# A change to a kernel

A Trainium2 kernel in raw Bass. Each change is traced through the code before it is run; then its result is given, and at the end why.

## The inputs

From the reference program:

~~~python
D_MODEL = 1024
BATCH = 1
SEQ = 256
DEPTH = 2
HEAD_DIM = 64
ROPE_DIM = HEAD_DIM // 4
ROPE_THETA = 500000.0
NORM_EPS = 1e-6
NEG_INF = -1e30
FORCE_SCORE = 1e6
NSA_HEADS = 8
NSA_KV_GROUPS = 2
NSA_HPG = NSA_HEADS // NSA_KV_GROUPS
CMP_LEN = 32
CMP_STRIDE = 16
SLC_BLOCK = 64
SLC_TOPK = 16
WINDOW = 512
FOX_HEADS = 8
Q_BLOCK = 128
SLC_SUB = 32
NSA_Q = NSA_HEADS * HEAD_DIM
NSA_KV = NSA_KV_GROUPS * HEAD_DIM
NSA_GATES = 3 * NSA_HEADS
FOX_W = FOX_HEADS * HEAD_DIM
A_SPLITS = (NSA_Q, NSA_KV, NSA_KV, NSA_KV, NSA_KV, NSA_KV, NSA_KV, NSA_GATES, FOX_W, FOX_W, FOX_W, FOX_HEADS)
IN_A_WIDTH = sum(A_SPLITS)
MIX_A_WIDTH = NSA_Q + FOX_W
GLA_HEADS = 4
GLA_DK = D_MODEL // 2
GLA_DV = D_MODEL
GLA_DK_HEAD = GLA_DK // GLA_HEADS
GLA_DV_HEAD = GLA_DV // GLA_HEADS
GLA_RANK = 16
GLA_TAU = 16.0
GLA_CHUNK = 64
C_SPLITS = (GLA_DK, GLA_DK, GLA_DV, GLA_DV, GLA_RANK)
IN_C_WIDTH = sum(C_SPLITS)
D_FF = ((8 * D_MODEL // 3 + 127) // 128) * 128
N_EXPERTS = 8
TOP_K = 2
~~~

The reference program's inputs, by name, type and shape:

~~~text
x: float32 [1, 256, 1024]
a_norm: float32 [1, 1024]
a_w_in: float32 [1, 1024, 2848]
a_q_norm: float32 [1, 64]
a_k_norm: float32 [1, 64]
a_pe_k: float32 [1, 32, 64]
a_pe_v: float32 [1, 32, 64]
a_cmp_k_w1: float32 [1, 2048, 64]
a_cmp_k_w2: float32 [1, 64, 64]
a_cmp_v_w1: float32 [1, 2048, 64]
a_cmp_v_w2: float32 [1, 64, 64]
a_gate_bias: float32 [1, 24]
a_fox_q_norm: float32 [1, 64]
a_fox_k_norm: float32 [1, 64]
a_fox_f_bias: float32 [1, 8]
a_w_out: float32 [1, 1024, 1024]
f_norm: float32 [1, 1024]
f_w_gate: float32 [1, 1024, 2816]
f_w_up: float32 [1, 1024, 2816]
f_w_down: float32 [1, 2816, 1024]
c_norm: float32 [1, 1024]
c_w_in: float32 [1, 1024, 3088]
c_w_a2: float32 [1, 16, 512]
c_b_a: float32 [1, 512]
c_o_norm: float32 [1, 256]
c_w_out: float32 [1, 1024, 1024]
m_norm: float32 [1, 1024]
m_router: float32 [1, 1024, 8]
m_w_gate: float32 [1, 8, 1024, 2816]
m_w_up: float32 [1, 8, 1024, 2816]
m_w_down: float32 [1, 8, 2816, 1024]
~~~

## The kernel

This version passes the check below. Parts that the changes do not touch are left out, as marked.

~~~python
from contextlib import ExitStack
import concourse.bass as bass
import numpy as np
from concourse import mybir
F32 = mybir.dt.float32
F32R = mybir.dt.float32r
BF16 = mybir.dt.bfloat16
I32 = mybir.dt.int32
U32 = mybir.dt.uint32
ALU = mybir.AluOpType
ACT = mybir.ActivationFunctionType
AX = mybir.AxisListType
P = 128
SEQ, DM = 256, 1024
NT = SEQ // P
NK = DM // P
HD = 64
NH = 8
# ... lines 19 to 23 left out
CH = 256
NCH = DFF // CH
BLK = 512
UB = 4
RAW = 6
SPLIT = 3
NE = 8
CAP = 128
SCATTER, TURN, GATHER = 2, 4, 6
OVER_ROUNDS = 3
GH = 4
NLEV = 7
RING = 3
A_IN_CG, C_IN_CG = 6, 6
U_A_IN = 0
U_A_OUT = U_A_IN + A_IN_CG * NK // UB
U_FFN = U_A_OUT + 2 * NK // UB
CHUNK_UNITS = (NK + 4) // UB
U_C_IN = U_FFN + NCH * CHUNK_UNITS
U_C_OUT = U_C_IN + C_IN_CG * NK // UB
U_MOE = U_C_OUT + 2 * NK // UB
EXP_UNITS = NCH * CHUNK_UNITS
U_END = U_MOE + NE * EXP_UNITS
W_END = U_END + 6
EXP_ORDER = [0, 1, 3, 4] + [3 * c + i for c in range(2, NCH) for i in (0, 1, 2)] + [3 * NCH + 2, 3 * NCH + 5]
HOLES = (U_MOE + 2, U_MOE + 4, U_END - 2, U_END - 2, U_END - 1, U_END - 1)
FRONT_WIDTH = {1: 288}
C_ID, C_TRI, C_ONES, C_IOTA, C_LEV = 0, 128, 256, 384, 512
C_ROPE = C_LEV + 64 * (NLEV - 1)
C_CROPE = C_ROPE + NT * 32
C_CBIAS = C_CROPE + 32
C_CMASK = C_CBIAS + NT * 16
C_HMASK = C_CMASK + NT * 16
C_REP = C_HMASK + 8
C_FOLD = C_REP + 2 * P
C_END = C_FOLD + NE
R_QN, R_KN, R_FQ, R_FK, R_ON, R_GB, R_FB = 0, 64, 128, 192, 256, 258, 282
R_NORM = 290
R_BA = R_NORM + 4 * NK
R_ROUTER = R_BA + GH
R_A1 = R_ROUTER + NK * NE
R_PE = R_A1 + NK * 16
R_END = R_PE + 2 * 16
def constants():
    c = np.zeros((P, C_END), np.float32)
    i = np.arange(P)
    c[:, C_ID:C_ID + P] = np.eye(P)
    c[:, C_TRI:C_TRI + P] = i[:, None] <= i[None, :]
    c[:, C_ONES:C_ONES + P] = 1.0
    c[:, C_IOTA:C_IOTA + P] = i[None, :]
    for l in range(NLEV - 1):
        w = 1 << l
        late = i[i // w % 2 == 1]
        c[:, C_LEV + 64 * l:C_LEV + 64 * (l + 1)] = i[:, None] // w == late[None, :] // w - 1
    inv = np.float32(500000.0) ** (-np.arange(0, 16, 2, dtype=np.float32) / np.float32(16))
    def rope(pos):
        ang = pos.astype(np.float32)[:, None] * inv[None, :].astype(np.float32)
        co, si = np.cos(ang), np.sin(ang)
        return np.concatenate([co, co, -si, si], axis=1).astype(np.float32)
    for t in range(NT):
        c[:, C_ROPE + 32 * t:C_ROPE + 32 * (t + 1)] = rope(t * P + i)
    ends = np.arange(NCMP) * 16 + 31
    c[0:NCMP, C_CROPE:C_CROPE + 32] = rope(ends)
    c[NCMP:2 * NCMP, C_CROPE:C_CROPE + 32] = rope(ends)
    for t in range(NT):
        seen = (ends[None, :] <= (t * P + i)[:, None])
        c[:, C_CBIAS + 16 * t:C_CBIAS + 16 * t + NCMP] = np.where(seen, 0.0, NEG)
        c[:, C_CMASK + 16 * t:C_CMASK + 16 * t + NCMP] = seen
    c[:, C_HMASK:C_HMASK + 8] = i[:, None] // 16 == np.arange(8)[None, :]
    c[:, C_FOLD:C_FOLD + NE] = i[:, None] % NE == np.arange(NE)[None, :]
    for g in range(NG):
        rep = (i[:, None] == i[None, :] % 16) & (i[None, :] // 64 == g) & (i[:, None] < NCMP)
        c[:, C_REP + g * P:C_REP + (g + 1) * P] = rep
# ... lines 97 to 109 stand in the diff
    with ctx:
        def sb(name, shape, dt=F32):
            return ctx.enter_context(nc.sbuf_tensor(name, shape, dt))
        def sem(name):
            return ctx.enter_context(nc.semaphore(name))
        raw = sb("raw", [P, RAW, UB, BLK])
        whi = sb("whi", [P, SPLIT, UB, BLK], F32R)
        wlo = sb("wlo", [P, SPLIT, UB, BLK], F32R)
        x = sb("x", [P, NT, DM])
        hn = sb("hn", [P, NT, DM])
        hT_hi = sb("hT_hi", [P, NK, SEQ], F32R)
# ... lines 121 to 127 stand in the diff
        ss = sb("ss", [P, NT])
        rstd = sb("rstd", [P, NT])
        mhalf = sb("mhalf", [P, 32])
        esc = sb("esc", [P, 2, 512])
        oss = sb("oss", [P, NT * GH])
        ors = sb("ors", [P, NT * GH])
        mxi = sb("mxi", [P, 2, 8], U32)
        ovi = sb("ovi", [1, 4], I32)
        ctx.enter_context(nc.sbuf_tensor("line_pad", [P, 8], F32))
        arena_ctx = ExitStack()
        arena = arena_ctx.enter_context(nc.sbuf_tensor("arena", [P, ARENA], F32))
        class Carve:
            def __init__(self):
                self.at = 0
            def __call__(self, n, dt=F32):
                a = arena[:, self.at:self.at + n]
                self.at += n
                assert self.at <= ARENA, self.at
                return a
        sw_router = sw[:, 0:128].rearrange("p (k w n) -> p k w n", k=NK, w=2)
        sw_a1 = sw[:, 128:384].rearrange("p (k w n) -> p k w n", k=NK, w=2)
        small_weights = [(sw_router, sml[:, R_ROUTER:R_ROUTER + NK * NE].rearrange("p (k n) -> p k n", k=NK)),
                         (sw_a1, sml[:, R_A1:R_A1 + NK * 16].rearrange("p (k n) -> p k n", k=NK))]
        ident = cst[:, C_ID:C_ID + P]
# ... lines 152 to 158 stand in the diff
        proj4 = front.rearrange("p (c t n) -> p c t n", c=A_IN_CG, t=NT)
        proj = [proj4[:, i, :, :] for i in (5, 0, 2, 3, 4, 1)]
        qT = c0(NH * SEQ).rearrange("p (h n) -> p h n", h=NH)
        keyT = c0(4 * SEQ).rearrange("p (h n) -> p h n", h=4)
        fqT = front[:, 2048:4096].rearrange("p (h n) -> p h n", h=NH)
        fkT = front[:, 4096:6144].rearrange("p (h n) -> p h n", h=NH)
        scr0 = c0.at
        cw1 = c0(2 * 16 * HD).rearrange("p (v j d) -> p v j d", v=2, j=16)
        cw2 = c0(2 * HD).rearrange("p (v d) -> p v d", v=2)
        kc2 = esc[:, :, :].rearrange("p b n -> p (b n)").rearrange("p (v g n) -> p v g n", v=2, g=NG)
        blkT = c0(2 * 16 * 30).rearrange("p (v j g n) -> p v j g n", v=2, j=16, g=NG)
        assert c0.at - scr0 >= 2560
        pbuf = arena[:, scr0:scr0 + 1024].rearrange("p (b n) -> p b n", b=2)
        ptb = arena[:, scr0 + 1024:scr0 + 2048].rearrange("p (b n) -> p b n", b=2)
        tmpo = arena[:, scr0 + 2048:scr0 + 2560]
        sq = hn[:, :, :].rearrange("p t n -> p (t n)")
        faug = arena[:, scr0:scr0 + 2 * NT * NH * 66].rearrange("p (w t h n) -> p w t h n", w=2, t=NT, h=NH)
        hss = c0(6 * 32).rearrange("p (w n) -> p w n", w=6)
        hrs = c0(6 * 32).rearrange("p (w n) -> p w n", w=6)
        rA = c0(256)
        rB = c0(256)
        gel = c0(4 * 64).rearrange("p (w n) -> p w n", w=4)
        kcm = c0(4 * 64).rearrange("p (w n) -> p w n", w=4)
        kcmpT = c0(32)
        vcmp = c0(2 * 64).rearrange("p (g d) -> p g d", g=2)
        vbd = c0(512)
        fz = c0(5 * 16).rearrange("p (w n) -> p w n", w=5)
        gat = c0(48)
        sc = c0(2 * 128).rearrange("p (t n) -> p t n", t=2)
        mc = c0(16)
        sumc = c0(16)
        facc = c0(16)
        pcT = c0(256).rearrange("p (t n) -> p t n", t=2)
        negm = c0(6 * 8).rearrange("p (s h) -> p s h", s=6)
        sums = c0(6 * 8).rearrange("p (s h) -> p s h", s=6)
        fac = c0(6 * 8).rearrange("p (s h) -> p s h", s=6)
        oacc = hn
        cg_ = Carve()
        gq = cg_(NT * 512).rearrange("p (t n) -> p t n", t=NT)
        gk = cg_(NT * 512).rearrange("p (t n) -> p t n", t=NT)
        ga = cg_(NT * 512)
        q1 = cg_(NT * 512)
        ring = cg_(RING * 2 * NT * 512).rearrange("p (i w n) -> p i w n", i=RING, w=2)
        tot_all = cg_(NT * 512)
        att = cg_(NT * 512).rearrange("p (t n) -> p t n", t=NT)
        gr = cg_(NT * DM).rearrange("p (t n) -> p t n", t=NT)
        a1T = cg_(SEQ)
        gv = hn
        roots, root_diag = esc[:, 0, 0:SEQ], esc[:, 1, 0:SEQ]
        gz, ge = ring[:, 0, 0, :], ring[:, 0, 1, :]
        gm = ring[:, 1, :, :]
        qfar, kfar, far = gq[:, 0, :], gq[:, 1, :], q1[:, 0:512]
        flat_q, flat_k = gq.rearrange("p t n -> p (t n)"), gk.rearrange("p t n -> p (t n)")
        def level_q(l):
            return q1 if l == 0 else ring[:, (l - 1) % RING, 0, :]
        def level_k(l):
            return flat_k if l == 0 else ring[:, (l - 1) % RING, 1, :]
        def total(l):
            return ga if l == 0 else tot_all[:, 1024 - (2048 >> l):1024 - (1024 >> l)]
        def block_of(a_, l, odd):
            w = 1 << l
            return a_.rearrange("p (b o w) -> p b o w", o=2, w=w)[:, :, odd, :]
        def totals(l, odd):
            return total(l).rearrange("p (b o) -> p b o", o=2)[:, :, odd:odd + 1].to_broadcast([P, 512 >> l, 1 << l])
        arena_ctx.close()
        sg = sb("sg", [P, 2, CH])
        hact = sb("hact", [P, 2, CH])
        h2_hi = sb("h2_hi", [P, 2, CH], F32R)
        h2_lo = sb("h2_lo", [P, 2, CH], F32R)
        hn_hi = sb("hn_hi", [P, NT, DM], F32R)
        hn_lo = sb("hn_lo", [P, NT, DM], F32R)
        y_hi = sb("y_hi", [P, DM], F32R)
        y_lo = sb("y_lo", [P, DM], F32R)
        disp = sb("disp", [P, NT, P], F32R)
        combT = sb("combT", [P, NT, P], F32R)
        gslot = sb("gslot", [P, 1])
        mtab = sb("mtab", [P, 400])
        tab_at = [0]
        def cf(n):
            a_ = mtab[:, tab_at[0]:tab_at[0] + n]
            tab_at[0] += n
            return a_
        lg = cf(16).rearrange("p (t n) -> p t n", t=2)
        mx = cf(16).rearrange("p (t n) -> p t n", t=2)
        idf = cf(16).rearrange("p (t n) -> p t n", t=2)
        ee = cf(2)
        w12 = cf(4).rearrange("p (t n) -> p t n", t=2)
        oh = cf(2 * 16).rearrange("p (w t n) -> p w t n", w=2, t=2)
        gate = cf(24).rearrange("p (t n) -> p t n", t=2)
        slot = cf(24).rearrange("p (t n) -> p t n", t=2)
        picked = cf(16).rearrange("p (t n) -> p t n", t=2)
        cur = cf(4).rearrange("p (w t) -> p w t", w=2)
        over = cf(2 * NE).rearrange("p (w n) -> p w n", w=2)
        osel = cf(OVER_ROUNDS * NE).rearrange("p (r n) -> p r n", r=OVER_ROUNDS)
        ovt = cf(NT * OVER_ROUNDS * NE).rearrange("p (t r n) -> p t r n", t=NT, r=OVER_ROUNDS)
        ovf = cf(4)
        NAMES = """x_in x_in1 ident_in gain_in const_in tile0 late_in w_hi w_lo units_used x_ready ss rstd root_diag roots_psum roots
            hT_psum hT_hi hT sw_hi sw_lo
            dve_chain act_chain pool_chain
            hn_lo hn_hi y_hi xg_tmp xg_hi h2_hi m_h2_hi proj kc_psum kc blk hid hid_in tanh gelu cmp2
            cmp2_sb kcmp_ss kcmp_rstd kcmp kcmpT_psum kcmpT vrep vbd head_ss head_rstd head_done gate_z
            gate_e fox_z fox_l fox_lf cum aug headT_psum headT foxT_psum foxT cmp_s cmp_d cmp_e cmp_p
            cmp_pT_psum cmp_pT cmp_o scores rowmax probs probsT_psum probsT pv o_done gu silu hact h2T_psum
            h2T a1 a1_sb z zb absz soft logd decay gla_qk gla_vr lev lev_copy lev_psum lev_taken far_sb gla_o gla_ss
            gla_rstd mixed first_rows logitsT_psum logitsT logits gap gap_exp picked rank route disp
            combT_psum combT rows_psum rows xg_psum xg cur m_silu m_hact m_h2T_psum m_h2T ysb scat out""".split()
        S = {n: sem(n) for n in NAMES}
        s_loaded = [sem(f"loaded{i}") for i in range(RAW)]
        def turned_before(g):
            return sum(NT * NK if j in GAINED else NT * 2 for j in range(g))
        def gain_col(g, k):
            return R_ON + k % 2 if g == 4 else R_NORM + NK * GAINED[g] + k
        def turned_at(g, t, k):
            return turned_before(g) + (t * NK + k + 1 if g in GAINED else t * 2 + k // 4 + 1)
        def loads_before(slot_, u):
            return len(range(slot_, u, RAW))
        att_units = []
        for br in range(3):
            for t in range(NT):
                n = 4 if t == 0 else 2
                att_units += [(br, t, h0, n) for h0 in range(0, NH, n)]
        AU = len(att_units)
        def seq_of(u):
            return att_units[u][0] * NT + att_units[u][1]
        ends_seq = [u for u in range(AU) if u == AU - 1 or seq_of(u + 1) != seq_of(u)]
        steps = [(c, t) for c in range(NCH) for t in range(NT)]
        X_MOE = 12
        def dense_g(c, half):
            return half if c == 0 else 3 * c - 1 + half
        def dense_d(c):
            return 4 + 3 * c if c < NCH - 1 else EXP_UNITS - 1
        def pos_g(c, half, fresh):
            return (2 * c if fresh and c < 2 else 3 * c - 2) + half
        def pos_d(c, drain):
            return EXP_UNITS - NCH + c if drain and c >= NCH - 2 else 3 * c + 6
        def loads_main(e, base, pos):
            return e * (16 * EXP_UNITS // RAW) + 16 * ((base + pos) // RAW + 1)
        def loads_over(e, pos):
            sl = (U_END + pos) % RAW
            per_round = len(range(pos % RAW, EXP_UNITS, RAW))
            return (e - NE) * (16 * per_round) + 16 * (loads_before(sl, U_END) + pos // RAW + 1)
        block = ctx.enter_context(nc.Block())
        @block.sync
        def _(sp):
            def fetch(u):
                hole = sum(u >= at for at in HOLES)
                sp.dma_start(raw[:, u % RAW, :, :], w_d[u + hole, :, :].rearrange("p (b n) -> p b n", b=UB))\
                  .then_inc(s_loaded[u % RAW], 16)
            sp.dma_start(x[:, 0, :], x_d[0:P, :]).then_inc(S["x_in"], 16)
            sp.dma_start(cst[:, C_ID:C_ID + P], const_d[:, C_ID:C_ID + P]).then_inc(S["ident_in"], 16)
            sp.dma_start(sml[:, :], small_d[:, :]).then_inc(S["gain_in"], 16)
            fetch(0)
            sp.dma_start(x[:, 1, :], x_d[P:2 * P, :]).then_inc(S["x_in1"], 16)
            fetch(1)
            sp.dma_start(cst[:, C_ID + P:C_END], const_d[:, C_ID + P:C_END]).then_inc(S["const_in"], 16)
            fetch(2)
            for dst, src in ((arena[:, scr0:scr0 + 2176], comp_d[:, :]), (msk_bits[:, :], mask_d[:, :]),
                             (wa2[:, :], wa2_d[:, :])):
                sp.dma_start(dst, src).then_inc(S["late_in"], 16)
            for u in range(3, RAW):
                fetch(u)
            def stream(first, last, hole):
                with sp.Fori(first, last) as it:
                    for s_ in range(RAW):
                        sp.wait_ge(S["w_lo"], (it - 1) * RAW + s_ + 1)
                        sp.dma_start(raw[:, s_, :, :], w_d[bass.ds(it * RAW + (s_ + hole), 1), :, :]
                                     .rearrange("a p (b n) -> p (a b) n", b=UB)).then_inc(s_loaded[s_], 16)
            def single(u):
                sp.wait_ge(S["w_lo"], u - RAW + 1)
                fetch(u)
            before, behind = (U_MOE + 2) // RAW, -(-(U_MOE + 4) // RAW)
            stream(1, before, 0)
            for u in range(before * RAW, behind * RAW):
                single(u)
            stream(behind, U_END // RAW, 2)
            for u in range(U_END // RAW * RAW, U_END):
                single(u)
            sp.wait_ge(S["route"], 1)
            n_over = sp.value_load(ovi[0:1, 0:1], min_val=0, max_val=OVER_ROUNDS)
            with sp.Fori(0, OVER_ROUNDS) as r:
                with sp.If(n_over > r):
                    who = sp.value_load(ovi[0:1, bass.ds(r + 1, 1)], min_val=0, max_val=NE - 1)
                    for i, at in enumerate(EXP_ORDER):
                        sp.wait_ge(S["w_lo"], r * EXP_UNITS + (U_END + max(0, i - RAW + 1)))
                        sl = (U_END + i) % RAW
                        sp.dma_start(raw[:, sl, :, :],
                                     w_d[bass.ds(who * EXP_UNITS + (U_MOE + at), 1), :, :]
                                     .rearrange("a p (b n) -> p (a b) n", b=UB)).then_inc(s_loaded[sl], 16)
            for t in range(NT):
                sp.wait_ge(S["x_ready"], n_over * 4 + (X_MOE + 4 * NE - 2 * (NT - 1 - t)))
                sp.dma_start(out_d[t * P:(t + 1) * P, :], x[:, t, :]).then_inc(S["out"], 16)
            sp.wait_ge(S["out"], NT * 16)
        @block.gpsimd
        def _(pool):
            chain = [0]
            def link(ins):
                chain[0] += 1
                ins.then_inc(S["pool_chain"], 1)
                pool.wait_ge(S["pool_chain"], chain[0])
            def inv_root(out, in_, width, n, done):
                r = in_.shape[0]
                link(nc.gpsimd.tensor_scalar(in_, in_, 1.0 / width, EPS, ALU.mult, ALU.add))
                nc.gpsimd.tensor_tensor(out, in_, mhalf[0:r, 0:n], ALU.pow).then_inc(S[done], 1)
            link(nc.gpsimd.memset(mhalf[:], -0.5))
# ... lines 363 to 368 stand in the diff
                inv_root(hrs[:, i, 0:n], hss[:, i, 0:n], HD, n, "head_rstd")
                if i == 1:
                    pool.wait_ge(S["kcmp_ss"], 1)
                    inv_root(hrs[0:30, 4, 0:1], hss[0:30, 4, 0:1], HD, 1, "kcmp_rstd")
            norm(1)
            norm(2)
            for t in range(NT):
                pool.wait_ge(S["gla_ss"], GH * (t + 1))
                inv_root(ors[:, t * GH:(t + 1) * GH], oss[:, t * GH:(t + 1) * GH], 256, GH, "gla_rstd")
            norm(3)
        @block.tensor
        def _(pe):
            mm = nc.tensor.matmul
            def mm3(out_, a_hi, a_lo, b_hi, b_lo, start, stop):
                mm(out_, a_hi, b_hi, start=start, stop=False)
                mm(out_, a_hi, b_lo, start=False, stop=False)
                return mm(out_, a_lo, b_hi, start=False, stop=stop)
            def transposes(src, g, t, ready):
                for half in range(2):
                    ready(half)
                    for j in range(4):
                        k = half * 4 + j
                        last = nc.tensor.transpose(bank[TURN_BANKS[g][t][half]][:, j * P:(j + 1) * P],
                                                   src[:, t, k * P:(k + 1) * P], ident)
                    last.then_inc(S["hT_psum"], 1)
            def turned_k(g, t, k):
                if g in GAINED or k % 4 == 0:
                    pe.wait_ge(S["hT"], turned_at(g, t, k))
            def keep_busy(n, b):
                for _ in range(n):
                    mm(bank[b][:, :], mident, msk[:, 0:512], start=True, stop=True)
            def small_products(g, parts, dst):
                for k in range(NK):
                    turned_k(g, 1, k)
                    w = parts[:, k, :, :].rearrange("p w n -> p (w n)")
                    mm(dst, w, hT_hi[:, k, :], start=(k == 0), stop=False)
                    last = mm(dst, w, hT_lo[:, k, :], start=False, stop=(k == NK - 1))
                return last
            def block_at(u0, b):
                u = u0 + b // UB
                return whi[:, u % SPLIT, b % UB, :], wlo[:, u % SPLIT, b % UB, :]
            def group(u0, cg, banks, width=BLK):
                for k in range(NK):
                    b = cg * NK + k
                    if b % UB == 0:
                        pe.wait_ge(S["w_lo"], u0 + b // UB + 1)
                    w_h, w_l = block_at(u0, b)
                    for t in range(NT):
                        last = mm3(bank[banks[t]][:, 0:width], hT_hi[:, k, t * P:(t + 1) * P],
                                   hT_lo[:, k, t * P:(t + 1) * P], w_h[:, 0:width], w_l[:, 0:width],
                                   k == 0, k == NK - 1)
                    if b % UB == UB - 1:
                        last.then_inc(S["units_used"], 1)
            def by_tile(u0, cg, banks, turn=None, hook_at=None, hook=None):
                for t in range(NT):
                    for k in range(NK):
                        b = cg * NK + k
                        if (t, k) == hook_at:
                            hook()
                        if turn is not None:
                            turned_k(turn, t, k)
                        if t == 0 and b % UB == 0:
                            pe.wait_ge(S["w_lo"], u0 + b // UB + 1)
                        w_h, w_l = block_at(u0, b)
                        last = mm3(bank[banks[t]][:, :], hT_hi[:, k, t * P:(t + 1) * P],
                                   hT_lo[:, k, t * P:(t + 1) * P], w_h, w_l, k == 0, k == NK - 1)
                        if t == NT - 1 and b % UB == UB - 1:
                            last.then_inc(S["units_used"], 1)
                    if t == 0:
                        last.then_inc(S["tile0"], 1)
            pe.wait_ge(S["ident_in"], 16)
            transposes(x, 0, 0, lambda half: pe.wait_ge(S["x_in"], 16))
            def in_group(cg):
# ... lines 442 to 462 left out
            for v in range(2):
                for j in range(16):
                    last = mm(bank[2][0:HD, v * 32:v * 32 + 30], cw1[:, v, j, :],
                              blkT[:, v, j, :, :].rearrange("p g n -> p (g n)"), start=(j == 0), stop=(j == 15))
            last.then_inc(S["hid"], 1)
            pe.wait_ge(S["head_done"], 1)
            pe.wait_ge(S["kc"], 4)
            for t in range(NT):
                for kk in range(4):
                    last = nc.tensor.transpose(bank[t][0:HD, kk * P:(kk + 1) * P],
                                               proj[0][:, t, 256 + kk * HD:256 + (kk + 1) * HD], ident)
                last.then_inc(S["headT_psum"], 1)
            in_group(3)
            pe.wait_ge(S["gelu"], 1)
            mm(bank[3][0:30, 0:HD], gel[0:HD, 3, 0:30], cw2[0:HD, 0, :], start=True, stop=True)
            for g in range(NG):
                last = mm(bank[3][0:NCMP, (g + 1) * HD:(g + 2) * HD], gel[0:HD, 3, 30 + NCMP * g:30 + NCMP * (g + 1)],
                          cw2[0:HD, 1, :], start=True, stop=True)
            last.then_inc(S["cmp2"], 1)
            in_group(4)
            pe.wait_ge(S["cmp2_sb"], 1)
            for g in range(NG):
                last = mm(bank[2][:, 0:HD], cst[0:NCMP, C_REP + g * P:C_REP + (g + 1) * P], vcmp[0:NCMP, g, :],
                          start=(g == 0), stop=(g == NG - 1))
            last.then_inc(S["vrep"], 1)
            pe.wait_ge(S["kcmp"], 1)
            nc.tensor.transpose(bank[3][0:HD, 256:286], kcm[0:30, 3, :], ident[0:30, 0:30]).then_inc(S["kcmpT_psum"], 1)
            in_group(5)
            pe.wait_ge(S["head_done"], 2)
            pe.wait_ge(S["vbd"], 1)
            pe.wait_ge(S["kcmpT"], 1)
            for i in range(4):
                t, half = i // 2, i % 2
                if i < 2:
                    pe.wait_ge(S["headT"], i + 1)
                for j in range(4):
                    h = half * 4 + j
                    last = nc.tensor.transpose(bank[i][0:HD, j * P:(j + 1) * P],
                                               proj[2][:, t, h * HD:(h + 1) * HD], ident)
                last.then_inc(S["headT_psum"], 1)
            pe.wait_ge(S["headT"], 3)
            pe.wait_ge(S["fox_lf"], 1)
            mm(bank[0][:, 0:8], tri, fz[:, 4, 0:8], start=True, stop=True)
            mm(bank[0][:, 8:16], ones, fz[:, 4, 0:8], start=True, stop=False)
            mm(bank[0][:, 8:16], tri, fz[:, 4, 8:16], start=False, stop=True).then_inc(S["cum"], 1)
            pe.wait_ge(S["proj"], 12)
            pe.wait_ge(S["headT"], 6)
            for t in range(NT):
                for h in range(NH):
                    g = h // 4
                    last = mm(bank[6][:, t * P + h * 16:t * P + h * 16 + NCMP], qT[0:HD, h, t * P:(t + 1) * P],
                              kcmpT[0:HD, g * NCMP:(g + 1) * NCMP], start=True, stop=True)
            last.then_inc(S["cmp_s"], 1)
            pe.wait_ge(S["aug"], 1)
            for i in range(8):
                w, t, half = i // 4, i // 2 % 2, i % 2
                if i % 4 == 0:
                    pe.wait_ge(S["head_done"], 3 + w)
                if i >= 4:
                    pe.wait_ge(S["foxT"], i - 3)
                for j in range(4):
                    h = half * 4 + j
                    last = nc.tensor.transpose(bank[i % 4][0:66, j * P:(j + 1) * P], faug[:, w, t, h, :], ident)
                last.then_inc(S["foxT_psum"], 1)
            pe.wait_ge(S["cmp_p"], 1)
            for t in range(NT):
                last = nc.tensor.transpose(bank[7][:, t * P:(t + 1) * P], sc[:, t, :], ident)
            last.then_inc(S["cmp_pT_psum"], 1)
            pe.wait_ge(S["cmp_pT"], 1)
            for t in range(NT):
                mm(bank[4 + t][:, :], pcT[:, t, :], vbd, start=True, stop=True).then_inc(S["cmp_o"], 1)
            def qk(u):
                br, t, h0, n = att_units[u]
                kw = (t + 1) * P
# ... lines 537 to 551 stand in the diff
                    pe.wait_ge(S["probsT"], u - 1)
                for j in range(4):
                    last = nc.tensor.transpose(bank[2 + u % 2][:, j * P:(j + 1) * P],
                                               pbuf[:, u % 2, j * P:(j + 1) * P], ident)
                last.then_inc(S["probsT_psum"], 1)
            def pv(u):
                br, t, h0, n = att_units[u]
                sq_ = seq_of(u)
                pe.wait_ge(S["probsT"], u + 1)
                if u == 0 or seq_of(u - 1) != sq_:
                    pe.wait_ge(S["o_done"], sq_ + 1)
                for j in range(n):
                    h = h0 + j
                    for kt_ in range(t + 1):
                        if br < 2:
                            v = proj[1][:, kt_, br * P + (h // 4) * HD:br * P + (h // 4 + 1) * HD]
                        else:
                            v = proj[5][:, kt_, h * HD:(h + 1) * HD]
                        m = j * (t + 1) + kt_
                        last = mm(bank[4 + sq_ % 2][:, h * HD:(h + 1) * HD], ptb[:, u % 2, m * P:(m + 1) * P], v,
# ... lines 572 to 577 stand in the diff
                if u + 2 < AU:
                    qk(u + 2)
                turn(u)
                if u >= 1:
                    pv(u - 1)
            pv(AU - 1)
            transposes(hn, 1, 0, lambda half: pe.wait_ge(S["o_done"], 7))
            by_tile(U_A_OUT, 0, A_OUT_BANKS[0], 1, (0, 4),
                    lambda: transposes(hn, 1, 1, lambda half: pe.wait_ge(S["o_done"], 8)))
            by_tile(U_A_OUT, 1, A_OUT_BANKS[1], None, (1, 2),
                    lambda: transposes(x, 2, 0, lambda half: pe.wait_ge(S["x_ready"], 1 + 2 * half)))
            def gate_up(i, half):
                c, t = steps[i]
                u = U_FFN + dense_g(c, half)
                if t == 0:
                    pe.wait_ge(S["w_lo"], u + 1)
                if half == 0 and i >= 2:
                    pe.wait_ge(S["hact"], i - 1)
                for k in range(4 * half, 4 * half + 4):
                    if i < 2:
                        turned_k(2, t, k)
                    last = mm3(bank[i % 2][:, :], hT_hi[:, k, t * P:(t + 1) * P], hT_lo[:, k, t * P:(t + 1) * P],
                               *block_at(u, k % 4), k == 0, k == NK - 1)
                if t == 1:
                    last.then_inc(S["units_used"], 1)
                elif half:
                    last.then_inc(S["gu"], 1)
            def hidden_T(i):
                pe.wait_ge(S["hact"], i + 1)
                if i:
                    pe.wait_ge(S["h2T"], i)
                for j in range(2):
                    last = nc.tensor.transpose(bank[2][:, j * P:(j + 1) * P], hact[:, i % 2, j * P:(j + 1) * P], ident)
                last.then_inc(S["h2T_psum"], 1)
            def down(i):
                c, t = steps[i]
                u = U_FFN + dense_d(c)
                if t == 0:
                    pe.wait_ge(S["w_lo"], u + 1)
                pe.wait_ge(S["h2T"], i + 1)
                for j in range(2):
                    for half in range(2):
                        last = mm3(bank[4 + 2 * t + half][:, :], h2_hi[:, i % 2, j * P:(j + 1) * P],
                                   h2_lo[:, i % 2, j * P:(j + 1) * P], *block_at(u, 2 * j + half),
                                   c == 0 and j == 0, c == NCH - 1 and j == 1)
                if t == 1:
                    last.then_inc(S["units_used"], 1)
                elif c == NCH - 1:
                    last.then_inc(S["first_rows"], 1)
            n = len(steps)
            for i in range(n):
                gate_up(i, 0)
                if i == 0:
                    transposes(x, 2, 1, lambda half: pe.wait_ge(S["x_ready"], 2 + 2 * half))
                gate_up(i, 1)
                if i >= 1:
                    hidden_T(i - 1)
                if i >= 2:
                    down(i - 2)
            hidden_T(n - 1)
            down(n - 2)
            down(n - 1)
            for t in range(NT):
                transposes(x, 3, t, lambda half: pe.wait_ge(S["x_ready"], 4 + 2 * t + half + 1))
            keep_busy(4, 5)
            pe.wait_ge(S["sw_lo"], 2)
            small_products(3, sw_a1, bank[6][0:32, 0:SEQ]).then_inc(S["a1"], 1)
            def spread_roots():
                pe.wait_ge(S["root_diag"], 1)
                for t in range(NT):
                    last = mm(bank[7][:, t * P:(t + 1) * P], ones, root_diag[:, t * P:(t + 1) * P], start=True, stop=True)
                last.then_inc(S["roots_psum"], 1)
            def decays():
                pe.wait_ge(S["a1_sb"], 1)
                for h in range(GH):
                    last = mm(bank[4 + h // 2][:, h % 2 * SEQ:(h % 2 + 1) * SEQ], wa2[:, h * P:(h + 1) * P],
# ... lines 654 to 671 left out
            def same_key():
                pe.wait_ge(S["gla_qk"], 8)
                for t in range(NT):
                    for h in range(GH):
                        c = slice(h * P, (h + 1) * P)
                        last = mm(bank[4 + t][:, c], gk[:, t, c], gq[:, t, c], start=True, stop=True)
                    last.then_inc(S["lev_psum"], 1)
            def level(l):
# ... lines 680 to 685 left out
                for m in range(NT * GH):
                    last = mm(b[:, m * 64:(m + 1) * 64].rearrange("p (b w) -> p b w", w=1 << l),
# ... lines 688 to 690 left out
            def far_keys():
# ... lines 692 to 694 left out
                for h in range(GH):
                    c = slice(h * P, (h + 1) * P)
                    last = mm(bank[LEVEL_BANKS[NLEV]][:, c], kfar[:, c], qfar[:, c], start=True, stop=True)
                last.then_inc(S["lev_psum"], 1)
            def mix_values(t):
                if t:
                    pe.wait_ge(S["far_sb"], 1)
                for h in range(GH):
                    o = bank[GLA_BANKS[2 * t + h // 2]][:, h % 2 * 256:(h % 2 + 1) * 256]
                    last = mm(o, att[:, t, h * P:(h + 1) * P], gv[:, t, h * 256:(h + 1) * 256],
                              start=True, stop=(t == 0))
                    if t == 1:
                        last = mm(o, far[:, h * P:(h + 1) * P], gv[:, 0, h * 256:(h + 1) * 256],
# ... lines 708 to 754 left out
            for t in range(NT):
                last = mm(bank[4][:, SEQ + t * 8:SEQ + t * 8 + 8], hact[0:16, 0, t * P:(t + 1) * P],
# ... lines 757 to 760 left out
            mm(bank[1][:, 0:8], tri, picked[:, 0, :], start=True, stop=True)
            mm(bank[1][:, 8:16], ones, picked[:, 0, :], start=True, stop=False)
            mm(bank[1][:, 8:16], tri, picked[:, 1, :], start=False, stop=True)
            mm(bank[1][:, 16:24], ones, picked[:, 0, :], start=True, stop=False)
            mm(bank[1][:, 16:24], ones, picked[:, 1, :], start=False, stop=True).then_inc(S["rank"], 1)
            def gather_rows(e):
                pe.wait_ge(S["disp"], e + 2)
                for half in range(2):
                    c = slice(half * BLK, (half + 1) * BLK)
                    for t in range(NT):
                        mm(bank[6 + half][:, :], disp[:, t, :], hn_hi[:, t, c], start=(t == 0), stop=False)
                        last = mm(bank[6 + half][:, :], disp[:, t, :], hn_lo[:, t, c], start=False, stop=(t == NT - 1))
# ... lines 773 to 781 left out
            def scatter(e, quarters, banks=SCATTER_BANKS):
                for i in quarters:
# ... lines 784 to 788 left out
                    mm(bank[banks[i]][:, :], combT[:, t, :], y_hi[:, half * BLK:(half + 1) * BLK],
                       start=True, stop=False)
                    mm(bank[banks[i]][:, :], combT[:, t, :], y_lo[:, half * BLK:(half + 1) * BLK],
                       start=False, stop=True).then_inc(S["scat"], 1)
            def expert(e, base, par, fresh=False, drain=False, second=False):
# ... lines 794 to 804 left out
                def m_hidden_T(c):
# ... lines 806 to 808 left out
                    for j in range(2):
                        last = nc.tensor.transpose(bank[2][:, j * P:(j + 1) * P],
                                                   hact[:, (par + c) % 2, j * P:(j + 1) * P], ident)
# ... lines 812 to 829 left out
                for c in range(NCH):
# ... lines 831 to 838 left out
                    if c == TURN:
# ... lines 840 to 843 left out
                        for t in range(NT):
                            last = mm(bank[6][:, 2 * P:2 * P + 1], disp[:, t, :].bitcast(F32), cur[:, 1, t:t + 1],
# ... lines 846 to 875 left out
        def _(act):
# ... lines 877 to 934 left out
            for i in range(4):
                t, half = i // 2, i % 2
                act.wait_ge(S["headT_psum"], 3 + i)
                nc.scalar.copy(qT[0:HD, half * 4:half * 4 + 4, t * P:(t + 1) * P],
# ... lines 939 to 947 left out
            for u in range(AU):
                br, t, h0, n = att_units[u]
                kw = (t + 1) * P
                act.wait_ge(S["rowmax"], u + 1)
                if u >= 2:
                    act.wait_ge(S["probsT_psum"], u - 1)
                for j in range(n):
                    last = A(pbuf[:, u % 2, j * kw:(j + 1) * kw], bank[SCORE_BANKS[u % 3]][:, j * kw:(j + 1) * kw], ACT.Exp,
                             scale=HD ** -0.5, bias=negm[:, seq_of(u), h0 + j:h0 + j + 1],
                             accum_out=sums[:, seq_of(u), h0 + j:h0 + j + 1])
                last.then_inc(S["probs"], 1)
# ... lines 959 to 970 left out
            for i, (c, t) in enumerate(steps):
# ... lines 972 to 975 left out
                else:
                    act.wait_ge(S["gu"], c + 1)
                A(sg[:, i % 2, :], bank[i % 2][:, 0:CH], ACT.Silu, scale=rstd[:, t:t + 1]).then_inc(S["silu"], 1)
                if t and c < NCH - 1:
                    split(freed + 3)
                if i >= 1:
                    act.wait_ge(S["h2T_psum"], i)
# ... lines 983 to 986 left out
            act.wait_ge(S["h2T_psum"], n_steps)
# ... lines 988 to 1154 left out
        def _(dve):
            V = nc.vector
            chain = [0]
            def link(ins):
                chain[0] += 1
                ins.then_inc(S["dve_chain"], 1)
                dve.wait_ge(S["dve_chain"], chain[0])
# ... lines 1162 to 1264 left out
            for t in range(NT):
                dve.wait_ge(S["headT_psum"], t + 1)
                V.tensor_copy(keyT[0:HD, :, t * P:(t + 1) * P], bank[t][0:HD, :].rearrange("p (h n) -> p h n", h=4))\
# ... lines 1268 to 1343 left out
            dve.wait_ge(S["cmp_pT_psum"], 1)
            V.tensor_copy(pcT, bank[7][:, 0:2 * P].rearrange("p (t n) -> p t n", t=NT)).then_inc(S["cmp_pT"], 1)
# ... lines 1346 to 1348 left out
            for t in range(NT):
                dve.wait_ge(S["cmp_o"], t + 1)
                V.tensor_tensor(heads(oacc[:, t, 0:512]), heads(bank[4 + t][:, :]), bc(facc[:, t * 8:t * 8 + 8], 2, HD),
                                ALU.mult).then_inc(S["o_done"], 1)
            def rowmax(u):
                br, t, h0, n = att_units[u]
                dve.wait_ge(S["scores"], u + 1)
                m = negm[:, seq_of(u), h0:h0 + n]
                link(V.tensor_reduce(m, bank[SCORE_BANKS[u % 3]][:, :].rearrange("p (h n) -> p h n", h=n), AX.X, ALU.max))
                V.tensor_scalar(m, m, -HD ** -0.5, None, ALU.mult).then_inc(S["rowmax"], 1)
            def take(q):
                br, t = q // NT, q % NT
                dve.wait_ge(S["pv"], ends_seq[q] + 1)
                o = heads(bank[4 + q % 2][:, :])
                link(V.reciprocal(fac[:, q, :], sums[:, q, :]))
                if br == 2:
                    V.tensor_tensor(heads(oacc[:, t, 512:1024]), o, bc(fac[:, q, :], 2, HD), ALU.mult)\
                     .then_inc(S["o_done"], 1)
                    return
                link(V.tensor_tensor(fac[:, q, :], fac[:, q, :], g4[:, t, :, br + 1], ALU.mult))
                link(V.tensor_tensor(heads(tmpo), o, bc(fac[:, q, :], 2, HD), ALU.mult))
                V.tensor_tensor(oacc[:, t, 0:512], oacc[:, t, 0:512], tmpo, ALU.add).then_inc(S["o_done"], 1)
            rowmax(0)
            rowmax(1)
            for u in range(AU):
                if u + 2 < AU:
                    rowmax(u + 2)
                dve.wait_ge(S["probsT_psum"], u + 1)
                if u >= 2:
                    dve.wait_ge(S["pv"], u - 1)
                V.tensor_copy(ptb[:, u % 2, :], bank[2 + u % 2][:, :]).then_inc(S["probsT"], 1)
# ... lines 1380 to 1399 left out
            for i, (c, t) in enumerate(steps):
# ... lines 1401 to 1403 left out
                dve.wait_ge(S["silu"], i + 1)
                V.scalar_tensor_tensor(hact[:, i % 2, :], bank[i % 2][:, CH:2 * CH], rstd[:, t:t + 1], sg[:, i % 2, :],
                                       ALU.mult, ALU.mult).then_inc(S["hact"], 1)
# ... lines 1407 to 1542 left out
            V.tensor_copy(hact[0:16, 0, :], bank[4][0:16, 0:SEQ]).then_inc(S["logitsT"], 1)
# ... lines 1544 to 1618 left out
            def expert(e, base, par, fresh=False, drain=False, second=False):
# ... lines 1620 to 1637 left out
                for c in range(NCH):
# ... lines 1639 to 1642 left out
                    V.tensor_tensor(hact[:, (par + c) % 2, :], sg[:, (par + c) % 2, :],
# ... lines 1644 to 1679 left out
def pack_blocks(w):
    rows, cols = w.shape
    n = -(-cols // BLK)
    out = np.zeros((n, rows // P, P, BLK), np.float32)
# ... lines 1684 to 1687 left out
def pack_ffn(wg, wu, wd):
# ... lines 1689 to 1691 left out
    return np.concatenate([np.concatenate([g, u], axis=3), d], axis=1)
def consumed():
# ... lines 1694 to 1697 left out
    return np.array([o[0] for o in order]), np.array([o[1] for o in order])
def layout(inp):
    a = np.asarray
    w = a(inp["a_w_in"])[0]
    cut = np.cumsum([512, 128, 128, 128, 128, 128, 128, 24, 512, 512, 512])
    qa, kc, vc, ksl, vsl, kwn, vwn, ga, qb, kb, vb, fb = np.split(w, cut, axis=1)
    first = pack_blocks(np.concatenate([kc, vc, ksl, kwn], axis=1))
    second = pack_blocks(np.concatenate([vsl, vwn, ga, fb], axis=1))
    a_in = np.concatenate([first, second] + [pack_blocks(m) for m in (qa, qb, kb, vb)])
# ... lines 1707 to 1711 left out
    stream = np.zeros((W_END, P, UB * BLK), np.float32)
    front = np.concatenate(parts)
# ... lines 1714 to 1717 left out
        at = U_MOE + e * EXP_UNITS
        for i, first in enumerate((at, at + 1, at + 8)):
            stream[first:first + EXP_UNITS:CHUNK_UNITS] = units[:, i]
    small = np.zeros((P, R_END), np.float32)
    for at, name in ((R_QN, "a_q_norm"), (R_KN, "a_k_norm"), (R_FQ, "a_fox_q_norm"), (R_FK, "a_fox_k_norm"),
                     (R_GB, "a_gate_bias"), (R_FB, "a_fox_f_bias")):
# ... lines 1724 to 1733 left out
    comp = np.zeros((P, 2176), np.float32)
# ... lines 1735 to 1737 left out
    return {"x": a(inp["x"])[0], "weights": stream, "constants": constants(), "masks": masks(), "small": small,
            "compress": comp, "w_a2": np.tile(a(inp["c_w_a2"])[0], (2, 1))}
# ... lines 1740 to 1748 left out
def kernel(**inputs):
# ... lines 1750 to 1752 left out
    arrays = {k: np.ascontiguousarray(v) for k, v in layout(inputs).items()}
# ... lines 1754 to 1759 left out
~~~

## The check

Each version is built for the chip and then run in the instruction-level simulator with its race detector on. The run must end, and the outputs must be finite and agree with the reference within bounds. A version can fail by a data race, a semaphore race, a deadlock, NaN or inf, wrong values, a read of memory that it has not written, or a refusal by the build. The simulator fills memory that was never written with NaN and refuses most reads of bytes that still belong to an earlier tile. The race detector takes semaphore waits and drains, with what follows from them, as order. Queue order serves between TensorE's matmuls and transposes, except in the row-tile case below; on another engine it does not order a compute instruction's write after an earlier compute instruction's read, whatever the distance. It also counts as data races, when nothing orders them, two engines on one PSUM bank and 32-partition quadrant, reads included; two matmuls from different row tiles of one tiling mode into one bank and quadrant; and two Pool instructions in which different Q7 cores both read or both write the same 16 partitions, the cores being counted from each operand's start partition. A wait on an engine's compute instruction covers its earlier compute instructions. Most reads of SBUF or PSUM bytes last written under another tensor's name are refused, padding included.

## Change 1, to the kernel above

~~~diff
--- before.py
+++ after.py
@@ -97,13 +97,11 @@
     return c
 def masks():
     i = np.arange(P)
-    m = np.zeros((P, 1024 + P), np.float32)
+    m = np.zeros((P, 512 + P), np.float32)
     late = np.where(i[:, None] >= i[None, :], 0.0, NEG)
     for h in range(4):
         m[:, h * P:(h + 1) * P] = late
-    m[:, 512 + 128:512 + 256] = late
-    m[:, 512 + 384:512 + 512] = late
-    m[:, 1024:1024 + P] = np.eye(P)
+    m[:, 512:512 + P] = np.eye(P)
     return (m.view(np.uint32) >> 16).astype(np.uint16)
 def trunk(nc, x_d, w_d, const_d, mask_d, small_d, comp_d, wa2_d, out_d):
     ctx = ExitStack()
@@ -121,7 +119,7 @@
         hT_lo = sb("hT_lo", [P, NK, SEQ], F32R)
         sw = sb("sw", [P, 384], F32R)
         cst = sb("cst", [P, C_END])
-        msk_bits = sb("msk_bits", [P, 1024 + P], mybir.dt.uint16)
+        msk_bits = sb("msk_bits", [P, 512 + P], mybir.dt.uint16)
         msk = msk_bits[:, :].bitcast(BF16)
         sml = sb("sml", [P, R_END])
         wa2 = sb("wa2", [32, 512])
@@ -152,7 +150,7 @@
         tri = cst[:, C_TRI:C_TRI + P]
         ones = cst[:, C_ONES:C_ONES + P]
         iota = cst[:, C_IOTA:C_IOTA + P]
-        mident = msk[:, 1024:1024 + P]
+        mident = msk[:, 512:512 + P]
         bank = [ctx.enter_context(nc.psum_tensor(f"bank{i}", [P, 512], F32)) for i in range(8)]
         c0 = Carve()
         front = c0(A_IN_CG * NT * BLK)
@@ -363,6 +361,8 @@
             def norm(n):
                 pool.wait_ge(S["ss"], NT * (n + 1))
                 inv_root(rstd[:], ss[:], DM, NT, "rstd")
+            link(nc.gpsimd.memset(qT[HD:66, :, :], 0.0))
+            link(nc.gpsimd.memset(keyT[HD:66, :, :], 0.0))
             norm(0)
             for i, n in enumerate((8, 16, 16, 16)):
                 pool.wait_ge(S["head_ss"], i + 1)
@@ -537,15 +537,16 @@
                 b = bank[SCORE_BANKS[u % 3]]
                 if u >= 3:
                     pe.wait_ge(S["probs"], u - 2)
-                mm(b[:, :], mident, msk[:, 512 * t:512 * t + 512], start=True, stop=False)
                 for j in range(n):
                     h = h0 + j
                     if br < 2:
-                        q, k = qT[0:HD, h, t * P:(t + 1) * P], keyT[0:HD, br * 2 + h // 4, 0:kw]
+                        q, k = qT[0:66, h, t * P:(t + 1) * P], keyT[0:66, br * 2 + h // 4, 0:kw]
                     else:
                         q, k = fqT[0:66, h, t * P:(t + 1) * P], fkT[0:66, h, 0:kw]
-                    last = mm(b[:, j * kw:(j + 1) * kw], q, k, start=False, stop=(j == n - 1))
-                last.then_inc(S["scores"], 1)
+                    mm(b[:, j * kw:(j + 1) * kw], q, k, start=(j == 0), stop=False)
+                own_keys = b[:, :].rearrange("p (h n) -> p h n", h=n)[:, :, t * P:(t + 1) * P]
+                mm(own_keys, mident, msk[:, 0:n * P].rearrange("p (h n) -> p h n", h=n), start=False, stop=True)\
+                  .then_inc(S["scores"], 1)
             def turn(u):
                 pe.wait_ge(S["probs"], u + 1)
                 if u >= 2:
@@ -572,6 +573,7 @@
                                   start=(kt_ == 0), stop=(kt_ == t))
                 last.then_inc(S["pv"], 1)
             pe.wait_ge(S["foxT"], 8)
+            pe.wait_ge(S["pool_chain"], 3)
             qk(0)
             qk(1)
             for u in range(AU):
~~~

### Trace

**Step 1. The hunks in order.**
- `masks()`: width 1152 becomes 640. The two-head half of the mask goes, and the identity moves to columns 512:640.
- `msk_bits`: [P, 640] uint16, 1024 bytes less per partition.
- `mident`: `msk[:, 512:640]`.
- Pool: two linked memsets of `qT[HD:66]` and `keyT[HD:66]` before `norm(0)`; they touch `pool_chain` and arena bytes.
- `qk`: the opening mask matmul goes. NSA operands grow from 64 to 66 rows, the start flag moves to `j == 0`, and a strided mask matmul ends the group and carries `scores`.
- PE: `pe.wait_ge(S["pool_chain"], 3)` after the `foxT` wait.

**Step 2. Does every reader of the mask fit the new width?** The array has 512 + 128 = 640 columns. `sp.dma_start(...)` takes `(msk_bits[:, :], mask_d[:, :])` whole; the declaration of `mask_d` is in lines left out, while the host array comes from `masks()` through `layout`. `keep_busy` reads `msk[:, 0:512]` and `mident`, both inside 640. `qk` now reads `msk[:, 0:n * P]`: 0:512 for n = 4, 0:256 for n = 2. No printed read reaches 640. The bytes are brought in under the `late_in` increments; the PE wait on them is not among the printed lines, and no removed line is such a wait. SBUF use falls.

**Step 3. Are the mask values placed as before?**
- t = 0: n = 4, kw = 128. `own_keys` is `[:, :, 0:128]` of [P, 4, 128], the whole bank; the mask is four copies of `late`. Same as before.
- t = 1: n = 2, kw = 256. `own_keys` is `[:, :, 128:256]` of [P, 2, 256], so bank columns 128:256 and 384:512. The mask columns 0:256 are two copies of `late`. The removed lines put `late` at exactly 128:256 and 384:512 and zero elsewhere.

Output [P, 2, 128] and moving operand [P, 2, 128] agree. Both mask operands are BF16, the output is fp32 with unit inner step inside one bank. Stationary `mident` transposed is itself, so row p keeps row p of the mask.

**Step 4. Do the written bits give sums rather than overwrites or stale adds?** Take u = 0 (br 0, t 0, n 4).
- j = 0, `start=True`: M = 128, so all four quadrants of the 2 KiB bank lose their bits; columns 0:128 are written and their bits set.
- j = 1, `start=False`: columns 128:256 have clear bits, so the matmul overwrites and sets them. j = 2 and j = 3 do likewise for 256:384 and 384:512.
- The mask matmul finds all 512 bits set and adds.

For a t = 1 unit: j = 0 takes 0:256, j = 1 takes 256:512, and the mask adds on two stretches. The last unit (br 2, t 1, h0 6) has the same pattern on `fqT`. The Trainium skill's PSUM page names this idiom: the start flag only on the first matmul in the bank and quadrant, with later groups on disjoint columns. All bank columns are freshly written, n*kw being 512 in both cases, so no old contents remain.

Does a column without `stop=True` matter? Columns 0:128 at t = 1 never see one. The skill page says the last flag behaves as 0x0, so the data is the same.

**Step 5. Who writes rows 64 and 65 before they are read?** `qT` is 8 × 256 columns on all partitions of `arena`, `keyT` 4 × 256. The printed copies write only `qT[0:HD...]` and `keyT[0:HD...]`. The new memsets cover `[HD:66, :, :]` of both, every head and column, under the name `arena`. The products of rows 64 and 65 are 0 × 0, so scores keep their values and no NaN enters.

Can something overwrite those rows between? `front` ends where `qT` begins (6 × 2 × 512 = 6144); `fqT` and `fkT` lie at 2048:6144 of `front`. The `late_in` load starts at `scr0`, after `keyT`. `faug`, `pbuf`, `ptb` and `tmpo` start at `scr0` or above it too. No printed writer meets these rows before the attention loop.

**Step 6. Is the count 3 right, and does it mean the second memset has finished?** Pool order: `link(memset(mhalf))` makes 1, qT makes 2, keyT makes 3. `link` waits after each, so the increments come one at a time. `norm(0)` then waits for `ss` and its link is the fourth, later than the third. The PE wait at 3 can therefore be met only once the third memset has completed, and it covers the earlier two. None of the three Pool instructions waits on PE, so no cycle forms. The Pool's own later waits use `chain[0]`, which includes the added links.

**Step 7. Are the memsets legal and ordered against neighbours?** They start at partition 64, two partitions, fp32 in SBUF; GpSimd may write SBUF. The neighbouring Pool instructions are separated by completed waits. ACT and DVE copies into rows 0:64 touch other partitions. Reads by PE follow the wait, since the first is `qk(0)`, directly after it. Compression scores use `qT[0:HD...]` and are untouched by the memset.

Later, the GLA buffers overlay these bytes. Each such writer must already follow the attention reads of rows 0:64; the chain from `scores` through `pv` and `o_done` also puts it after the memsets via the PE wait. The exact writers' waits are in lines left out.

**Step 8. Row tiles and bank sharing within `qk`.** K = 66 exceeds 64, so each operand spans three 32-row groups from partition 0, as the forgetting-attention branch already has; the mask has K = 128 from partition 0. All start at row 0, so no two row tiles at different positions of one mode meet in a bank. Queue order then serves among these TensorE writes.

Against other engines: bank reuse is still guarded by `probs >= u - 2` for u ≥ 3. For u = 3 that is `probs >= 1`, unit 0, whose exponentials came after `rowmax` 1. `scores` still gets one increment per unit, now on the last matmul, covering the earlier ones; `rowmax` waits for u + 1.

**Step 9. Does the order of addition change values?** The mask adds 0 or a huge negative after the product rather than before. Unmasked entries are the same, and masked ones remain far below the row maximum and vanish in the exponential.

**Step 10. Weighing.** No certain fault appears. The riskiest new access is the read of rows 64:66 of `qT` and `keyT`, closed by the two memsets together with `pe.wait_ge(S["pool_chain"], 3)`. The next is the single start flag for several heads, closed by the bank-wide clearing of bits. What remains is an unseen writer of those arena rows or an unseen declaration of the mask shape. The forecast is a pass.

Verdict before the run: it passes the check (chance of passing: 88 in 100).

### Result

The version passed the check. It also gave the right result on a Trainium2 chip.

## Why change 1 passed

A near version failed with a data race:

~~~text
RaceCondition: Serialization hazard (Pool instruction with Q7 core 0 writing SBUF partitions 64-79 then Pool instruction with Q7 core 4 writing SBUF partitions 64-79): the earlier instruction is Pool instruction #7 and engine Pool is only synchronized with Pool instructions through #5 when the current instruction issues; two Q7 cores both reading, or both writing, the same 16 SBUF partitions at the same time can corrupt data and hang the Pool engine (seen on trn2 hardware). Make the Pool engine wait for the earlier instruction's completion before it issues the current one.
Earlier instruction:
[cut]
~~~

From that version to this one:

~~~diff
--- before.py
+++ after.py
@@ -257,5 +257,5 @@
             cmp2_sb kcmp_ss kcmp_rstd kcmp kcmpT_psum kcmpT vrep vbd head_ss head_rstd head_done gate_z
             gate_e fox_z fox_l fox_lf cum aug headT_psum headT foxT_psum foxT cmp_s cmp_d cmp_e cmp_p
-            cmp_pT_psum cmp_pT cmp_o padded scores rowmax probs probsT_psum probsT pv o_done gu silu hact h2T_psum
+            cmp_pT_psum cmp_pT cmp_o scores rowmax probs probsT_psum probsT pv o_done gu silu hact h2T_psum
             h2T a1 a1_sb z zb absz soft logd decay gla_qk gla_vr lev lev_copy lev_psum lev_taken far_sb gla_o gla_ss
             gla_rstd mixed first_rows logitsT_psum logitsT logits gap gap_exp picked rank route disp
@@ -362,6 +362,6 @@
                 pool.wait_ge(S["ss"], NT * (n + 1))
                 inv_root(rstd[:], ss[:], DM, NT, "rstd")
-            nc.gpsimd.memset(qT[HD:66, :, :], 0.0).then_inc(S["padded"], 1)
-            nc.gpsimd.memset(keyT[HD:66, :, :], 0.0).then_inc(S["padded"], 1)
+            link(nc.gpsimd.memset(qT[HD:66, :, :], 0.0))
+            link(nc.gpsimd.memset(keyT[HD:66, :, :], 0.0))
             norm(0)
             for i, n in enumerate((8, 16, 16, 16)):
@@ -574,5 +574,5 @@
                 last.then_inc(S["pv"], 1)
             pe.wait_ge(S["foxT"], 8)
-            pe.wait_ge(S["padded"], 2)
+            pe.wait_ge(S["pool_chain"], 3)
             qk(0)
             qk(1)
~~~

The easiest place to break was the Pool queue around the two new memsets. `qT[HD:66, :, :]` and `keyT[HD:66, :, :]` start at partition 64, so Q7 core 0 writes partitions 64-79's share there. The next Pool instruction, in `norm(0)`, is `link(nc.gpsimd.tensor_scalar(in_, in_, ...))` on `ss[:]`, which starts at partition 0; its core 4 writes partitions 64-79.

The near version issued both memsets with only `.then_inc(S["padded"], 1)`, and Pool itself never waited on that semaphore. Its message names exactly core 0 then core 4 writing 64-79, with Pool synchronized only through #5 and the earlier instruction being #7. The pair is likely the `keyT` memset and that `tensor_scalar`.

Here `link(...)` adds `pool.wait_ge(S["pool_chain"], chain[0])`, so Pool waits for 2 and then 3 before going on. The rule comes from the message and the stated check; the Trainium skill's GPSIMD page likewise warns that consecutive Pool instructions are no barrier between cores.

The same count serves PE: `pe.wait_ge(S["pool_chain"], 3)` stands before `qk(0)`, so the zeroed rows are ready. In `qk`, `start=(j == 0)` clears the bank's bits once, later heads overwrite, and the mask adds.

The trace in hindsight. The forecast was right. Step 6 decided it: the `link` waits make 1, 2, 3 and complete before `norm(0)`. Step 7 says neighbouring Pool instructions "are separated by completed waits", which is the closing fact, but neither step works out that the start at partition 64 shifts the core map, and step 10 ranks the PE read as riskiest instead. So the decisive line was found without the hazard it prevents.

Steps 2, 5, 7 and 9 rested in part on left-out lines: the `mask_d` declaration and PE's `late_in` wait, other arena writers, the GLA writers' waits, and the value of `NEG`. The pass settles these for the simulator, and the chip run gave the right result.

To carry over. When a Pool instruction on operands starting at a partition other than 0 is added, recount the Q7 cores from that start and check that Pool itself waits for its completion before a neighbour that writes the same 16 partitions from another core. A semaphore that only another engine waits on does not by itself do this.
